# A change to a kernel

A Trainium2 kernel in raw Bass. Each change is traced through the code before it is run; then its result is given, and at the end why.

## The inputs

From the reference program:

~~~python
D_MODEL = 1024
BATCH = 1
SEQ = 256
DEPTH = 2
N_MIXERS = 2
NORM_EPS = 1e-6
GDN_K_HEADS = 8
GDN_V_HEADS = 16
GDN_HEAD_K = 128
GDN_HEAD_V = 128
GDN_CONV = 4
GDN_CHUNK = 64
GDN_QK = GDN_K_HEADS * GDN_HEAD_K
GDN_V = GDN_V_HEADS * GDN_HEAD_V
GDN_CONV_DIM = 2 * GDN_QK + GDN_V
GDN_PROJ = GDN_CONV_DIM + GDN_V + 2 * GDN_V_HEADS
SC_WIDTH = 2 * D_MODEL
SC_CONV = 3
SC_PROJ = 4 * SC_WIDTH
N_GDN_LAYERS = (DEPTH + 1) // 2
N_SC_LAYERS = DEPTH // 2
DEPTH_2 = 1
RET_HEADS = D_MODEL // 256
RET_QK_DIM = D_MODEL
RET_V_DIM = 2 * D_MODEL
RET_HEAD_QK = RET_QK_DIM // RET_HEADS
RET_HEAD_V = RET_V_DIM // RET_HEADS
RET_CHUNK = 128
ROPE_BASE = 10000.0
GN_EPS = 1e-5
CONV_DIM = D_MODEL
CONV_WIDTH = 31
LN_EPS = 1e-5
RMS_EPS = 1e-6
IN_SPLITS = (RET_QK_DIM, RET_QK_DIM, RET_V_DIM, RET_V_DIM, CONV_DIM, CONV_DIM, CONV_DIM, D_MODEL, D_MODEL)
IN_WIDTH = sum(IN_SPLITS)
_drawn_inputs = setup_inputs
def setup_inputs(seed=0):
    out = dict(first_inputs(seed))
    for name, value in second_inputs(seed + 1).items():
        if name != "x":
            out[name + "_2"] = value
    return out
def setup_inputs(seed=0):
    import zlib
    import numpy as np
    out = dict(_drawn_inputs(seed))
    spreads = {}
    factors = {'b_ada_2': 4.65,
     'pre_norm_g_2': 8.0,
     'conv_b_2': 23.637,
     'conv_ln_g_2': 8.0,
     'conv_ln_b_2': 42.948,
     'post_norm_g_2': 8.0}
    for name, (base, spread) in spreads.items():
        noise = np.random.default_rng([zlib.crc32(name.encode()), seed]).standard_normal(out[name].shape)
        drawn = base * np.exp(spread * noise) if base else spread * noise
        out[name] = __import__('jax').numpy.asarray(drawn.astype(out[name].dtype))
    for name, factor in factors.items():
        out[name] = (out[name] * factor).astype(out[name].dtype)
    return out
~~~

## The kernel

This version passes the check below. Parts that the changes do not touch are left out, as marked.

~~~python
import math
from contextlib import ExitStack
import numpy as np
import concourse.bass as bass
from concourse import mybir
F32 = mybir.dt.float32
F32R = mybir.dt.float32r
I32 = mybir.dt.int32
ACT = mybir.ActivationFunctionType
ALU = mybir.AluOpType
AX_X = mybir.AxisListType.X
P = 128
SEQ = 256
NT = SEQ // P
D = 1024
KT = D // P
KH2 = KT // 2
ROPE_BASE = 10000.0
RMS_EPS = 1e-6
# ... lines 20 to 27 left out
RH, RDK, RDV = 4, 256, 512
# ... lines 29 to 43 left out
CC = 256
RING = 4
PHASES = [("qkv", 16), ("z", 8), ("gdn_out", 8), ("sc_in", 32), ("sc_out", 8), ("glu", 8), ("qk", 8), ("v", 8),
          ("zret", 8), ("zconv", 4), ("gates", 8), ("ret_out", 8), ("conv_out", 4), ("w_out", 4)]
# ... lines 48 to 53 stand in the diff
FIRST = {}
COUNT = dict(PHASES)
_g = 0
for _n, _c in PHASES:
    FIRST[_n] = _g
# ... lines 59 to 80 left out
def build(nc, x_in, pre_norm_w, post_norm_w, gdn_w_in, gdn_conv_w, gdn_A_log, gdn_dt_bias, gdn_norm_w, gdn_w_out,
# ... lines 82 to 84 left out
    with ctx:
# ... lines 86 to 90 left out
        def at(name, offset, shape, dt=F32):
            return nc.alloc_sbuf_tensor_at(name, shape, dt, offset=offset)
# ... lines 93 to 102 left out
        K = 1024
        o_raw = top[0]
        raw = [new(f"w_raw{s}", [P, KT, CC]) for s in range(RING)]
        w_hi = [new(f"w_hi{s}", [P, KH2, CC], F32R) for s in range(4)]
        w_lo = [new(f"w_lo{s}", [P, KH2, CC], F32R) for s in range(4)]
        x = new("x", [P, NT, D])
        o_hT, o_yT, o_ada, o_ar = room(16 * K), room(32 * K), room(8 * K), room(64 * K)
        hT = at("hT", o_hT, [P, KT, 2, SEQ], F32R)
        hT_hi, hT_lo = hT[:, :, 0, :], hT[:, :, 1, :]
# ... lines 112 to 117 left out
        row = at("row", o_row, [P, D])
# ... lines 119 to 132 left out
        ss, ms, part, rstd, yss = new("ss", [P, 4]), new("ms", [P, 4]), new("part", [P, 4]), new("rstd", [P, 4]), new("yss", [P, NT, D // CW2])
        o_ss, o_rs = new("o_ss", [P, NT, VH]), new("o_rs", [P, NT, VH])
        freq = new("freq", [P, 1])
        gst, gmv, grs, gnm = new("gst", [P, NT, 6]), new("gmv", [P, NT, 2]), new("grs", [P, NT]), new("gnm", [P, NT])
# ... lines 137 to 143 stand in the diff
        G = at("G", o_ar + 32 * K, [P, VH, SEQ])
        kept = zo[:, :, 3 * CW2:4 * CW2].rearrange("p t (u e n) -> p t u e n", u=2, e=2)
        PT = at("PT", o_ar + 48 * K, [P, NT, VH, P])
        cacc = [at(f"cacc{s}", o_yT + (24 + 2 * s) * K, [P, 2, SEQ]) for s in range(2)]
        sq = [at(f"sq{s}", o_yT + (28 + 2 * s) * K, [P, 2, SEQ]) for s in range(2)]
        ba_raw = at("ba_raw", o_ar + 32 * K, [P, KT, P])
        ba_hi = at("ba_hi", o_ar + 36 * K, [P, KT, P], F32R)
        ba_lo = at("ba_lo", o_ar + 40 * K, [P, KT, P], F32R)
# ... lines 152 to 158 left out
        S = [qkvT[:, 0:VH, 0:P], S1[:, :, :]]
# ... lines 160 to 165 left out
        kdec, R, U, V, s1 = (at(n, o_hT + 2 * s * K, [P, HG, P]) for s, n in enumerate(("kdec", "R", "U", "V", "s1")))
# ... lines 167 to 187 left out
        glu, rp1, rp2 = (at(n, o_t + 2 * s * K, [P, 2, SEQ]) for s, n in enumerate(("glu", "rp1", "rp2")))
# ... lines 189 to 195 left out
        decay = at("decay", o_ada, [P, RH, 3 * P])
        trig = at("trig", o_ada + 6 * K, [P, 2, SEQ])
        pos_i = at("pos_i", o_ar + 28 * K, [P, SEQ], I32)
# ... lines 199 to 204 left out
        raw_ready = [sem(f"raw_ready{s}") for s in range(RING)]
        hi_ready, lo_ready = sem("hi_ready"), sem("lo_ready")
        half_done = sem("half_done")
# ... lines 208 to 211 left out
        vecs_loaded, small_loaded, ba_loaded, rope_loaded = (
            sem(n) for n in ("vecs_loaded", "small_loaded", "ba_loaded", "rope_loaded"))
        row_loaded, decay_loaded, cleared, padded = (
            sem(n) for n in ("row_loaded", "decay_loaded", "cleared", "padded"))
        small_turned, small_ready = sem("small_turned"), sem("small_ready")
        pre_ss, pre_rstd, xn_ready = sem("pre_ss"), sem("pre_rstd"), sem("xn_ready")
        turned, hx_ready, hhi_ready, h_ready = (
            sem(n) for n in ("turned", "hx_ready", "hhi_ready", "h_ready"))
        y_ready, post_rstd = sem("y_ready"), sem("post_rstd")
        x_ready = sem("x_ready")
# ... lines 222 to 284 left out
        def tokens(t):
            return slice(t * P, (t + 1) * P)
        def block_of(t, k):
            return bank(4 + 2 * t + k // 4, P)[:, k % 4, :]
        def sums_of(t):
            return psum[:, 2 + 2 * t, 0:CC]
        def turned_by(n, t, k):
            return KT // 2 + KT // 2 * (n - 1) + 2 * t + k // KH2 + 1
        def highs_by(n, t, k):
            return KT + 2 * KT * (n - 1) + (KT + (2 if n == 2 else 0)) * t + k + 1
# ... lines 295 to 311 left out
        def _(sp):
# ... lines 313 to 316 left out
            def chunk(g, slot, src, wait=True):
                if wait:
                    sp.wait_ge(lo_ready, g * 2 - 2 * (RING - 1))
                o = raw[slot][:, :, :] if src.shape[-1] == CC else wide(raw[slot])
                sp.dma_start(o, src).then_inc(raw_ready[slot], 16)
            def phase(name, where, with_ada=False, start=0, of=cols):
                g0 = FIRST[name]
                def step(i):
                    for j in range(4):
# ... lines 326 to 328 left out
                        if with_ada and j < ADA:
                            if not isinstance(i, int):
                                sp.wait_ge(ada_used, i * ADA + (j + 1))
# ... lines 332 to 337 stand in the diff
                        step(i)
                else:
                    step(start)
# ... lines 341 to 348 left out
            sp.dma_start(raw[0][:, 0:KH2, :], qkv_cols(0)[:, 0:KH2, :]).then_inc(half_loaded, 16)
            sp.dma_start(vecs[:, 0, :], gdn_conv_w[0].rearrange("j (n p) -> (j n) p", p=P)).then_inc(taps_loaded, 16)
            sp.dma_start(raw[0][:, KH2:KT, :], qkv_cols(0)[:, KH2:KT, :]).then_inc(raw_ready[0], 16)
# ... lines 352 to 419 left out
            def four_pieces(w):
                return lambda i, j: (w, j * (KH2 * P), i * CW2)
            for j in (0, 1, 3, 2):
# ... lines 423 to 426 left out
                chunk(FIRST["gdn_out"] + j, j, wide_cols(gdn_w_out[0], j * (KH2 * P), 0))
            sp.dma_start(row[:, :], post_norm_w[0:1, :].to_broadcast([P, D])).then_inc(row_loaded, 16)
# ... lines 429 to 438 stand in the diff
            phase("glu", lambda i, j: (win, 0, i * 512 + ((o_uv if j % 2 else o_ug) + j // 2 * CC)))
            sp.wait_ge(x_ready, 2 * NT * OUT_PIECES)
            sp.dma_start(row[:, :], post_norm_g_2[0:1, :].to_broadcast([P, D])).then_inc(row_loaded, 16)
            phase("qk", lambda i, j: (win, 0, i * 1024 + (o_k + j * CC)))
            phase("v", two_pieces(win, o_v), of=wide_cols)
            phase("zret", two_pieces(win, o_zr), of=wide_cols)
            phase("zconv", lambda i, j: (win, 0, o_zc + j * CC))
# ... lines 446 to 449 left out
            for t in range(NT):
                for q in range(OUT_PIECES):
                    c = slice(q * D // OUT_PIECES, (q + 1) * D // OUT_PIECES)
                    sp.wait_ge(x_ready, (2 * NT + t) * OUT_PIECES + q + 1)
                    sp.dma_start(out[0, t * P:(t + 1) * P, c], x[:, t, c]).then_inc(out_done, 16)
            sp.wait_ge(out_done, 16 * NT * OUT_PIECES)
        VECS, SMALL = 16 * 9, 16 * 5
        @block.tensor
        def _(pe):
# ... lines 459 to 462 left out
            def first_chunk(g, o):
                pe.wait_ge(bank_free, g + 1)
                for h in range(2):
                    pe.wait_ge(*((hi_ready, h + 1) if h else (quarter_hi, 1)))
                    for k in range(h * KH2, (h + 1) * KH2):
                        if k == 2:
                            pe.wait_ge(hi_ready, 1)
                        pe.wait_ge(hhi_ready, k + 1)
                        for m in range(2):
                            pe.matmul(o[:, m, :], w_hi[h][:, k % KH2, m * P:(m + 1) * P], hT_hi[:, k, :], start=k == 0 and m == 0, stop=False,
                                      skip_group_check=True)
                    pe.wait_ge(lo_ready, h + 1)
# ... lines 475 to 477 left out
                    for k in range(h * KH2, (h + 1) * KH2):
                        if k % 2 == 0:
                            pe.wait_ge(h_ready, k // 2 + 1)
                        for m in range(2):
                            mm = pe.matmul(o[:, m, :], w_hi[h][:, k % KH2, m * P:(m + 1) * P], hT_lo[:, k, :], start=False, stop=k == KT - 1,
                                           skip_group_check=True)
                    mm.then_inc(half_done, 1)
            def turn_block(n, t):
                for k in range(KT):
                    if k % KH2 == 0:
                        pe.wait_ge(xn_ready, (NT * n + t) * 2 + k // KH2 + 1)
# ... lines 489 to 520 stand in the diff
            def turn_back(n, o):
                for t in range(NT):
                    pe.wait_ge(tok_copied, NT * (n - 1) + t + 1)
                    for m in range(2):
                        mm = pe.transpose(o[:, m, tokens(t)], tok[:, t, m * P:(m + 1) * P], ident)
                mm.then_inc(half_done, 1)
            def chunk(i, g0, j, a_hi, a_lo, midway=None):
                o = bank(j)
                pe.wait_ge(bank_free, i * 4 + (g0 + j + 1))
                for h in range(2):
                    s = j % 2 * 2 + h
                    pe.wait_ge(hi_ready, i * 8 + (2 * (g0 + j) + h + 1))
# ... lines 533 to 540 left out
                    pe.wait_ge(lo_ready, i * 8 + (2 * (g0 + j) + h + 1))
                    for m in range(2):
                        mine = slice(m * P, (m + 1) * P)
                        for k in range(KH2):
                            ka = h * KH2 + k
                            mm = pe.matmul(o[:, m, :], w_lo[s][:, k, mine], a_hi[:, ka, :], start=False, stop=ka == KT - 1, skip_group_check=True)
                    mm.then_inc(half_done, 1)
            def chunk_apart(i, g0, j, midway=None):
# ... lines 549 to 561 stand in the diff
                            ka = h * KH2 + k
                            mm = pe.matmul(o, w_lo[s][:, k, mine], hT_hi[:, ka, :], start=False, stop=ka == KT - 1, skip_group_check=True)
                    mm.then_inc(half_done, 1)
            def wide_hi(g, h, m, b, a_hi, a_lo, k, start):
                s, mine = g % 2 * 2 + h, slice(m * P, (m + 1) * P)
                for e in range(2):
                    ka = k + 2 * h + e
                    pe.matmul(psum[:, b + m, :], a_hi[:, ka, mine], wide(w_hi[s])[:, e, :], start=start and h == 0 and e == 0, stop=False, skip_group_check=True)
# ... lines 570 to 576 left out
            def wide_half(g, h, b, a_hi, a_lo, k, start, stop, operand=None):
                if operand is not None:
                    pe.wait_ge(operand[0], operand[1] + k // 2 + h + 1)
                pe.wait_ge(hi_ready, 2 * g + h + 1)
                for m in range(NT):
                    wide_hi(g, h, m, b, a_hi, a_lo, k, start)
                pe.wait_ge(lo_ready, 2 * g + h + 1)
# ... lines 584 to 586 left out
            def wide_last(g, b, a_hi, a_lo, k, operand=None):
                for m in range(NT):
                    for h in range(2):
                        if m == 0:
                            if operand is not None:
                                pe.wait_ge(operand[0], operand[1] + k // 2 + h + 1)
                            pe.wait_ge(hi_ready, 2 * g + h + 1)
                        wide_hi(g, h, m, b, a_hi, a_lo, k, False)
                        if m == 0:
                            pe.wait_ge(lo_ready, 2 * g + h + 1)
# ... lines 597 to 614 left out
            def wide_blocks(g, b, a_hi, a_lo, k, between=None):
                for m in range(NT):
                    for c in range(2):
                        for h in range(2):
                            if m == 0:
                                pe.wait_ge(hi_ready, 2 * (g + c) + h + 1)
                            wide_hi(g + c, h, m, b, a_hi, a_lo, k + c * KH2, False)
                            if m == 0:
                                pe.wait_ge(lo_ready, 2 * (g + c) + h + 1)
# ... lines 624 to 642 left out
            def phase(name, a_hi, a_lo, beside=None, first=None, midway=None):
# ... lines 644 to 646 left out
                def step(i):
                    for j in range(4):
                        ahead = isinstance(i, int) and i == 0
# ... lines 650 to 668 left out
            def keep_clock(times):
                for _ in range(times):
                    pe.matmul(bank(1, P)[:, 0:C_LOW + 1, :], ident, const[:, 0:C_LOW + 1, :], start=True, stop=True)
# ... lines 672 to 811 left out
            def apply(p, stage):
# ... lines 813 to 817 left out
                if stage == 1:
                    pe.wait_ge(s6_ready, GROUPS.index((p, 0)) + 1)
# ... lines 820 to 822 left out
                    if p == 1:
                        pe.wait_ge(bank_free, 4 + FIRST["gdn_out"])
# ... lines 825 to 840 left out
                if stage == 4:
                    pe.wait_ge(s6_ready, GROUPS.index((p, 1)) + 1)
# ... lines 843 to 859 left out
            for r in range(ROUNDS):
                if r < 8:
                    level5_w(r)
                if r < 4:
                    g, h, m = FIRST["z"] + Z_AHEAD, r // 2, r % 2
                    pe.wait_ge(lo_ready, 2 * g + h + 1)
# ... lines 866 to 880 left out
                        turn_y(p)
                if r >= OUT_FROM:
                    c, h = (r - OUT_FROM) // 2, (r - OUT_FROM) % 2
# ... lines 884 to 890 stand in the diff
                pe.wait_ge(ada_used, MOD_PARTS)
                pe.wait_ge(bank_free, 4 + FIRST["sc_out"] + 4)
                for q in range(P // BS):
# ... lines 894 to 900 stand in the diff
                    pe.wait_ge(gate_diag, 1)
                    for k in range(KT):
                        mm = pe.matmul(bank(4 + k // 4, P)[:, k % 4, :], ones, gdiag[:, k, :], start=True, stop=True)
                    mm.then_inc(gate_row, 1)
            phase("glu", hT_hi, hT_lo, beside=gate_rows, midway=lambda: turn_back(2, bank(0)))
            phase("qk", hT_hi, hT_lo)
# ... lines 907 to 982 left out
        def _(act):
            def split_hi(g0, i, j, h):
                if isinstance(i, int) and g0 + 4 * i + j >= CHUNKS:
                    return
                slot = j % RING
                if h == 0 and (g0, i, j) != (0, 0, 0):
                    act.wait_ge(raw_ready[slot], i * 16 + 16 * ((g0 + j) // RING + 1))
                act.wait_ge(half_done, i * 8 + (2 * (g0 + j) + h + 1))
                act.activation(w_hi[j % 2 * 2 + h][:, :, :], raw[slot][:, h * KH2:(h + 1) * KH2, :], ACT.Copy).then_inc(hi_ready, 1)
# ... lines 992 to 1007 stand in the diff
                            each(i, j, i * 8 + (2 * (g0 + j) + 6))
                if unroll:
                    for i in range(COUNT[name] // 4):
                        step(i)
                elif apart:
                    step(0)
                    with act.Fori(1, COUNT[name] // 4) as i:
                        step(i)
                else:
                    loop(act, COUNT[name] // 4, step)
            def x_square(n, t, q):
# ... lines 1019 to 1021 left out
                else:
                    act.wait_ge(x_ready, (NT * (n - 1) + t) * OUT_PIECES + q + 1)
                act.activation(junk[:, t, c], x[:, t, c], ACT.Square, scale=D ** -0.5, accum_out=ss[:, 2 * t + q:2 * t + q + 1]).then_inc(pre_ss, 1)
            def x_root(n, t):
                act.wait_ge(pre_ss, (NT * n + t) * 2 + 2)
                act.wait_ge(pre_rstd, (NT * n + t) * 2 + 1)
                act.activation(ms[:, t:t + 1], ss[:, 2 * t + 1:2 * t + 2], ACT.Sqrt, bias=part[:, t:t + 1]).then_inc(pre_std, 1)
# ... lines 1029 to 1035 stand in the diff
                act.wait_ge(small_turned, 1)
                act.activation(gain1[:, :], psum[:, 2, 0:2 * KT], ACT.Copy).then_inc(small_ready, 1)
                act.wait_ge(half_loaded, 16)
                act.wait_ge(half_done, 1)
                act.activation(w_hi[0][:, 0:2, :], raw[0][:, 0:2, :], ACT.Copy).then_inc(quarter_hi, 1)
                act.wait_ge(small_ready, 1)
                for kp in range(KT // 2):
                    act.wait_ge(turned, kp + 1)
                    for k in (2 * kp, 2 * kp + 1):
                        act.activation(hT_hi[:, k, :], bank(4 + kp)[:, k % 2, :], ACT.Copy, scale=gain(k)).then_inc(hhi_ready, 1)
                    if kp == KT // 4 - 1:
                        act.wait_ge(raw_ready[0], 16)
                        act.wait_ge(hi_ready, 1)
                        split_hi(0, 0, 0, 1)
                split_hi(0, 0, 1, 0)
            def block_norms(n, g, gain, shift=None):
                def highs(t, ks):
                    for k in ks:
                        act.wait_ge(turned, turned_by(n, t, k))
                        if shift is None:
                            act.activation(hT_hi[:, k, tokens(t)], block_of(t, k), ACT.Copy, scale=gain(k)).then_inc(hhi_ready, 1)
                        else:
                            act.activation(hT_hi[:, k, tokens(t)], block_of(t, k), ACT.Identity, scale=gain(k), bias=shift(k)).then_inc(hhi_ready, 1)
                    if shift is not None and ks[-1] == KT - 1:
                        for k in (KT - 2, KT - 1):
                            act.activation(hx[:, k, tokens(t)], block_of(t, k), ACT.Identity, scale=gain(k), bias=shift(k)).then_inc(hhi_ready, 1)
                def copied(t):
                    act.wait_ge(block_done, 3 * (n - 1) + 2 + t)
                    act.activation(tok[:, t, :], sums_of(t), ACT.Copy).then_inc(tok_copied, 1)
# ... lines 1065 to 1078 stand in the diff
                                      accum_out=yss[:, t, block:block + 1])
            def y_root(t):
                return act.activation(ms[:, 2 + t:3 + t], yss[:, t, 1:2], ACT.Sqrt, bias=part[:, 2 + t:3 + t]).then_inc(post_std, 1)
            def y_norm(n, name):
                mid, last = (COUNT[name] - 2 if n == 2 else COUNT[name] // 2 - 1), COUNT[name] - 1
                g0 = FIRST[name]
                def each(i, j, done):
# ... lines 1086 to 1090 left out
                    if c == last:
                        b = 2
                        act.wait_ge(block_done, 3 * n + 1)
                        y_square(n, b, 1, 0).then_inc(y_squared, 1)
                        act.wait_ge(y_squared, 4 * n + NT + 1)
# ... lines 1096 to 1106 stand in the diff
                        y_root(1)
                return each
            def col(v):
# ... lines 1110 to 1126 left out
            def exps(n):
                p, c = n // NT, n % NT
                if n in FALLS_ORDER:
                    act.wait_ge(fall_v_ready, FALLS_ORDER.index(n) + 1)
                else:
                    act.wait_ge(fall_ready, (3, 6, 7).index(n) + 1)
# ... lines 1133 to 1136 left out
            def keep_scores(n):
                act.wait_ge(kq_ready, n + 1)
                kq = psum[:, KEY_BANK[n], :].rearrange("p (e s n) -> p e s n", e=2, s=2)
                act.activation(kept[:, (n - LATE) // 2, (n - LATE) % 2, :, :], kq[:, :, 0, :], ACT.Copy).then_inc(e_ready, 1)
# ... lines 1141 to 1143 left out
            def squares(n):
# ... lines 1145 to 1148 left out
                act.activation(sq[n % 2][:, :, :], qkvT[:, 2 * QKV[n]:2 * QKV[n] + 2, :], ACT.Square).then_inc(sq_ready, 1)
            act.activation(warm[:, 0:1], eps_r[:, :], ACT.Silu)
            for c in range(COUNT["qkv"]):
# ... lines 1152 to 1166 left out
                if c == 11:
                    act.wait_ge(small_turned, 4)
                    act.activation(nbT[:, :], psum[0:NT * VH, 6, 0:P], ACT.Copy).then_inc(nbT_ready, 1)
                if c == 3:
# ... lines 1171 to 1176 left out
                    act.activation(gl[gr, :], gl[gr, :], ACT.Exp, scale=-1.0).then_inc(gate_a, 1)
# ... lines 1178 to 1229 left out
            def apply(p, stage):
# ... lines 1231 to 1249 left out
                if stage == 4:
                    act.wait_ge(vn_done, p + 1)
                    act.activation(V[:, :, :], b0, ACT.Copy).then_inc(vn_ready, 1)
                if stage == 5:
# ... lines 1254 to 1256 left out
                    act.activation(osq[1][:, :, :], qS[p % 2][:, :, :], ACT.Square).then_inc(osqb_ready, 1)
# ... lines 1258 to 1261 left out
            def turn_y(q):
                for kp in (2 * q, 2 * q + 1):
                    act.wait_ge(yT_turned, kp + 1)
                    act.activation(yT_hi[:, 2 * kp:2 * kp + 2, :], bank(2 + kp % 2), ACT.Copy, scale=nw_col[:, :]).then_inc(yhi_ready, 1)
            for r in range(ROUNDS):
                if r == 4:
                    act.wait_ge(pt_ready, NT * NPAIR)
                    act.wait_ge(half_done, 4 + 2 * FIRST["gdn_out"])
                    act.activation(zo[:, :, 3 * CW2:4 * CW2], psum[:, 4:6, :], ACT.Silu).then_inc(bank_free, 2)
# ... lines 1271 to 1288 left out
            def sc_each(i, j, done):
# ... lines 1290 to 1301 left out
                act.activation(sc_part[:, j % 2, :, :], psum[:, 2 * j:2 * j + 2, SEQ:2 * SEQ], ACT.Copy).then_inc(sc_act, 1)
                if j == 3:
# ... lines 1304 to 1306 left out
                    act.activation(yT_hi[:, bass.ds(i * 2, 2), :], sc_yz[:, :, :], ACT.Copy).then_inc(yhi_ready, 1)
# ... lines 1308 to 1315 left out
            chunks("sc_out", beside_sc_out, unroll=True, held=2)
            block_norms(2, FIRST["glu"], lambda k: gain2[:, k:k + 1], lambda k: mod[:, k:k + 1])
            def glu_each(i, j, done):
                if j % 2 == 0:
                    act.wait_ge(half_done, done)
                    act.activation((glu, rp1)[j // 2][:, :, :], bank(j), ACT.Sigmoid).then_inc(glu_ready, 1)
            chunks("glu", glu_each)
            chunks("qk")
            def tokens_out(dst, func):
                def each(i, j, done):
                    if j % 2:
                        act.wait_ge(half_done, done)
                        act.activation(dst[:, :, bass.ds(i * 1024 + j // 2 * CW2, CW2)], psum[:, j - 1:j + 1, :], func).then_inc(bank_free, 2)
# ... lines 1329 to 1336 left out
            def group_norm(h):
# ... lines 1338 to 1342 left out
                for t in range(NT):
# ... lines 1344 to 1346 left out
                    act.activation(og[t][:, :], psum[:, 4 + n % 4, :], ACT.Identity, scale=grs[:, t:t + 1], bias=gnm[:, t:t + 1]).then_inc(gn_ready, 1)
# ... lines 1348 to 1359 left out
            def split_two(q):
                for kp in (2 * q, 2 * q + 1):
# ... lines 1362 to 1364 left out
                    act.activation(yT_hi[:, 2 * kp:2 * kp + 2, :], bank(4 + kp % 4), ACT.Copy).then_inc(yhi_ready, 1)
# ... lines 1366 to 1368 left out
            def layer_norm(i, j, done):
                c = 4 * i + j
                if c == 1:
                    for q in range(KT // 2):
                        pair = slice(2 * q, 2 * q + 2)
                        act.wait_ge(xc_ready, q + 1)
                        act.activation(a2[:, pair, :], cv[:, pair, :], ACT.Square).then_inc(a2_ready, 1)
                if c == 3:
                    act.wait_ge(var_done, 1)
                    act.activation(lnm[:, 1, :], psum[:, 7, 0:SEQ], ACT.Sqrt, scale=1.0 / D, bias=eps_n[:, :]).then_inc(ln_step, 1)
# ... lines 1379 to 1383 left out
                if c in (5, 6):
                    for q in range(2 * (c - 5), 2 * (c - 4)):
                        pair = slice(2 * q, 2 * q + 2)
                        act.wait_ge(lnz_ready, q + 1)
                        act.activation(cT_hi[:, pair, :], cv[:, pair, :], ACT.Copy).then_inc(chi_ready, 1)
            chunks("ret_out", layer_norm, unroll=True)
            act.activation(warm[:, 1:2], eps_r[:, :], ACT.Sqrt)
            def merged_hi(b):
                for q in (2 * b, 2 * b + 1):
                    act.wait_ge(mg_turned, q + 1)
                    act.activation(hT_hi[:, 2 * q:2 * q + 2, :], bank(4 + q), ACT.Copy).then_inc(mhi_ready, 1)
# ... lines 1395 to 1403 left out
        def _(pool):
# ... lines 1405 to 1408 left out
            pool.tensor_scalar(keep[:, :], const[:, C_LOW, :], -1.0, 1.0, ALU.mult, ALU.add).then_inc(filled, 1)
# ... lines 1410 to 1420 left out
            pool.wait_ge(qkv_ready, COUNT["qkv"])
# ... lines 1422 to 1424 left out
            pool.wait_ge(lo_ready, 2 * (FIRST["z"] + 7))
# ... lines 1426 to 1428 left out
            for p in range(NPAIR):
                for n in {0: (4, 5), 1: (6, 7)}.get(p, ()):
                    mask(n)
                if p == 0:
                    pool.wait_ge(half_done, 4 + 2 * FIRST["gdn_out"])
# ... lines 1434 to 1448 left out
            pool.tensor_tensor(ln_sum[0][:, :, :], cv[:, 0:2, :], cv[:, 2:4, :], ALU.add).then_inc(ln_sum_step, 1)
            pool.wait_ge(ln_sum_step, 1)
            pool.wait_ge(cv_step, CW * 6)
            pool.tensor_tensor(ln_sum[0][:, :, :], ln_sum[0][:, :, :], cv[:, 4:6, :], ALU.add).then_inc(ln_sum_step, 1)
            pool.wait_ge(a2_ready, 2)
            pool.tensor_tensor(ln_sum[1][:, :, :], a2[:, 0:2, :], a2[:, 2:4, :], ALU.add).then_inc(ln_sum_step, 1)
            pool.wait_ge(ln_sum_step, 3)
            pool.wait_ge(a2_ready, 3)
            pool.tensor_tensor(ln_sum[1][:, :, :], ln_sum[1][:, :, :], a2[:, 4:6, :], ALU.add).then_inc(ln_sum_step, 1)
        @block.vector
        def _(dve):
            def part_lo(o, whole, hi):
                return dve.tensor_tensor(o, whole, hi.bitcast(F32), ALU.subtract)
            def split_lo(g0, i, j, h):
                if isinstance(i, int) and g0 + 4 * i + j >= CHUNKS:
                    return
# ... lines 1465 to 1470 stand in the diff
                if lead is not None:
                    lead()
                def step(i):
                    for j in range(4 if upto is None else min(4, upto - 4 * i)):
                        if sooner is not None:
                            sooner(j)
                        if not unroll or ahead <= 4 * i + j <= COUNT[name] - max(held, 1):
# ... lines 1478 to 1483 stand in the diff
                            each(i, j, i * 8 + (2 * (g0 + j) + 6))
                if unroll:
                    for i in range(COUNT[name] // 4):
                        step(i)
                elif apart:
                    step(0)
                    with dve.Fori(1, COUNT[name] // 4) as i:
                        step(i)
                elif before_last is not None:
                    loop(dve, COUNT[name] // 4 - 1, step)
                    before_last()
                    step(COUNT[name] // 4 - 1)
                else:
                    loop(dve, COUNT[name] // 4, step)
            def x_part(n, t):
                dve.wait_ge(pre_ss, (NT * n + t) * 2 + 1)
                dve.tensor_scalar(part[:, t:t + 1], ss[:, 2 * t:2 * t + 1], RMS_EPS, None, ALU.add).then_inc(pre_rstd, 1)
            def x_rstd(n, t):
                dve.wait_ge(pre_std, NT * n + t + 1)
                dve.reciprocal(rstd[:, t:t + 1], ms[:, t:t + 1]).then_inc(pre_rstd, 1)
            def normed(n, t):
                dve.wait_ge(pre_rstd, (NT * n + t) * 2 + 2)
                for q in range(2):
                    c = slice(q * CW2, (q + 1) * CW2)
                    dve.tensor_scalar(xn[:, t, c], x[:, t, c], rstd[:, t:t + 1], None, ALU.mult).then_inc(xn_ready, 1)
# ... lines 1509 to 1515 stand in the diff
                    c = slice(q * CW2, (q + 1) * CW2)
                    dve.tensor_scalar(xn[:, t, c], x[:, t, c], rstd[:, t:t + 1], None, ALU.mult).then_inc(xn_ready, 1)
                part_first(0)
                x_rstd(0, 0)
# ... lines 1520 to 1526 left out
                dve.tensor_copy(w_hi[0][:, 2:KH2, :], raw[0][:, 2:KH2, :]).then_inc(hi_ready, 1)
                dve.wait_ge(quarter_hi, 1)
                dve.wait_ge(hi_ready, 1)
                part_lo(w_lo[0][:, :, :], raw[0][:, 0:KH2, :], w_hi[0][:, :, :]).then_inc(lo_ready, 1)
                dve.wait_ge(small_ready, 1)
                for kp in range(KT // 2):
                    dve.wait_ge(hhi_ready, 2 * kp + 2)
                    for k in (2 * kp, 2 * kp + 1):
                        i = dve.scalar_tensor_tensor(out=hT_lo[:, k, :], in0=bank(4 + kp)[:, k % 2, :], scalar=gain(k),
                                                     in1=hT_hi[:, k, :].bitcast(F32), op0=ALU.mult, op1=ALU.subtract)
                    i.then_inc(h_ready, 1)
                    if kp == KT // 4 - 1:
# ... lines 1539 to 1568 stand in the diff
                dve.wait_ge(row_loaded, 16 * (n + 1))
                dve.wait_ge(y_squared, 4 * n + NT * block + t + 1)
                return dve.tensor_tensor(xn[:, t, columns], psum[:, b + t, :], row[:, columns], ALU.mult)
            def x_next(n, t, scaled):
# ... lines 1573 to 1576 left out
                for q in range(OUT_PIECES):
                    c = slice(q * D // OUT_PIECES, (q + 1) * D // OUT_PIECES)
                    dve.scalar_tensor_tensor(out=x[:, t, c], in0=xn[:, t, c], scalar=rstd[:, 2 + t:3 + t], in1=x[:, t, c],
                                             op0=ALU.mult, op1=ALU.add).then_inc(x_ready, 1)
            def y_norm(n, name, between=None):
                mid, last = (COUNT[name] - 2 if n == 2 else COUNT[name] // 2 - 1), COUNT[name] - 1
                g0 = FIRST[name]
                def each(i, j, done):
                    c = 4 * i + j
                    if c == mid:
                        y_piece(n, 0, 0, 0).then_inc(y_ready, 1)
                        y_piece(n, 0, 0, 1).then_inc(bank_free, COUNT[name] // 2)
                    if c == mid + 1:
                        dve.tensor_scalar(part[:, 2:2 + NT], yss[:, :, 0], RMS_EPS, None, ALU.add).then_inc(post_rstd, 1)
                    if c == last:
                        b = 2
# ... lines 1593 to 1605 stand in the diff
            def col(v, k):
                return par[:, 1, v + k:v + k + 1]
            dve.memset(eps_r[:, :], RMS_EPS)
# ... lines 1609 to 1946 left out
            def glu_each(i, j, done):
# ... lines 1948 to 2083 left out
def shape_constants():
# ... lines 2085 to 2091 left out
    for level in range(NLEV):
        b = 2 ** level
        same = (i[:, None] // (2 * b)) == (i[None, :] // (2 * b))
        low = same & (i[:, None] // b % 2 == 1) & (i[None, :] // b % 2 == 0)
# ... lines 2096 to 2102 left out
    decays = _np.zeros((P, RH, 3 * P), _np.float32)
# ... lines 2104 to 2125 left out
~~~

## The check

Each version is built for the chip and then run in the instruction-level simulator with its race detector on. The run must end, and the outputs must be finite and agree with the reference within bounds. A version can fail by a data race, a semaphore race, a deadlock, NaN or inf, wrong values, a read of memory that it has not written, or a refusal by the build. The simulator fills memory that was never written with NaN and refuses most reads of bytes that still belong to an earlier tile.

## Change 1, to the kernel above

~~~diff
--- before.py
+++ after.py
@@ -48,6 +48,7 @@
 ORDER = [name for name, _ in PHASES]
 READ_BY = {name: "act" if name in ("z", "v", "zret", "zconv", "gates") else "dve" for name in ORDER}
 DEEP = ("gdn_out", "sc_out", "ret_out")
+DEEP_NEXT = ("sc_in", "glu")
 CW2 = 2 * CC
 OUT_PIECES = 2
 HANDED = [name for before, name in zip(ORDER, ORDER[1:]) if READ_BY[name] != READ_BY[before]]
@@ -137,7 +138,9 @@
         xn = at("xn", o_ar, [P, NT, D])
         hx = at("hx", o_ar + 8 * K, [P, KT, SEQ])
         tok = at("tok", o_ar + 24 * K, [P, NT, CC])
-        junk = at("junk", o_ar + 8 * K, [P, NT, D])
+        junk0, junk = at("junk0", o_ar + 8 * K, [P, NT, D]), at("junk", o_ar + 56 * K, [P, NT, D])
+        first_hi = [at(f"first_hi{n}", o_ar + o * K, [P, KT, CC], F32R) for n, o in ((1, 8), (2, 44))]
+        first_lo = [at(f"first_lo{n}", o_ar + o * K, [P, KT, CC], F32R) for n, o in ((1, 16), (2, 36))]
         vecs = at("vecs", o_ada + 4 * K, [P, 4, P])
         qkvT = at("qkvT", o_ar, [P, 4 * KT, SEQ])
         zo = at("zo", o_ar + 32 * K, [P, NT, GV])
@@ -332,6 +335,10 @@
                             sp.dma_start(ada[j][:, :], w_ada_2[0][bass.ds(i * P, P), j * D:(j + 1) * D]).then_inc(ada_ready[j], 16)
                 if with_ada:
                     step(0)
+                    sp.wait_ge(x_ready, NT * OUT_PIECES)
+                    sp.dma_start(row[:, :], post_norm_w[1:2, :].to_broadcast([P, D])).then_inc(row_loaded, 16)
+                    sp.dma_start(decay[:, :, :], decays).then_inc(decay_loaded, 16)
+                    sp.dma_start(pos_i[:, :], positions_2.to_broadcast([P, SEQ])).then_inc(rope_loaded, 16)
                     start = 1
                 if COUNT[name] // 4 - start > 1:
                     with sp.Fori(start, COUNT[name] // 4) as i:
@@ -429,10 +436,6 @@
             phase("gdn_out", four_pieces(gdn_w_out[0]), start=1, of=wide_cols)
             sp.wait_ge(y_op_ready, KT)
             phase("sc_in", lambda i, j: (sc_w_in[0], 0, i * CC + (0, 2 * SCW, SCW, 3 * SCW)[j]), with_ada=True)
-            sp.wait_ge(x_ready, NT * OUT_PIECES)
-            sp.dma_start(row[:, :], post_norm_w[1:2, :].to_broadcast([P, D])).then_inc(row_loaded, 16)
-            sp.dma_start(decay[:, :, :], decays).then_inc(decay_loaded, 16)
-            sp.dma_start(pos_i[:, :], positions_2.to_broadcast([P, SEQ])).then_inc(rope_loaded, 16)
             phase("sc_out", four_pieces(sc_w_out[0]), of=wide_cols)
             win = w_in_2[0]
             o_k, o_v, o_zr, o_uv, o_ug, o_zc, o_g = 0, 2 * D, 4 * D, 6 * D, 7 * D, 8 * D, 9 * D
@@ -489,32 +492,36 @@
                     mm = pe.transpose(block_of(t, k), xn[:, t, k * P:(k + 1) * P], ident)
                     if k % KH2 == KH2 - 1:
                         mm.then_inc(turned, 1)
-            def first_tokens(n, g, fill):
+            def first_tokens(n, g):
+                w_high, w_low = first_hi[n - 1], first_lo[n - 1]
                 def high(t, h):
-                    s = g % 2 * 2 + h
                     pe.wait_ge(hi_ready, 2 * g + h + 1)
                     for k in range(h * KH2, (h + 1) * KH2):
                         pe.wait_ge(hhi_ready, highs_by(n, t, k))
-                        pe.matmul(sums_of(t), hT_hi[:, k, tokens(t)], w_hi[s][:, k % KH2, :], start=k == 0, stop=False, skip_group_check=True)
+                        pe.matmul(sums_of(t), hT_hi[:, k, tokens(t)], w_high[:, k, :], start=k == 0, stop=False, skip_group_check=True)
                     pe.wait_ge(lo_ready, 2 * g + h + 1)
                     for k in range(h * KH2, (h + 1) * KH2):
-                        pe.matmul(sums_of(t), hT_hi[:, k, tokens(t)], w_lo[s][:, k % KH2, :], start=False, stop=False, skip_group_check=True)
+                        pe.matmul(sums_of(t), hT_hi[:, k, tokens(t)], w_low[:, k, :], start=False, stop=False, skip_group_check=True)
                 def low(t, h):
-                    s = g % 2 * 2 + h
                     for k in range(h * KH2, (h + 1) * KH2):
                         if k % 2 == 0:
                             pe.wait_ge(h_ready, lows_by(n, t, k))
-                        mm = pe.matmul(sums_of(t), hT_lo[:, k, tokens(t)], w_hi[s][:, k % KH2, :], start=False, stop=k == KT - 1, skip_group_check=True)
+                        mm = pe.matmul(sums_of(t), hT_lo[:, k, tokens(t)], w_high[:, k, :], start=False, stop=k == KT - 1, skip_group_check=True)
                     return mm
                 turn_block(n, 0)
-                keep_clock(fill[0])
                 high(0, 0)
-                keep_clock(fill[1])
-                low(0, 0)
-                high(0, 1)
-                turn_block(n, 1)
+                if n == 1:
+                    high(0, 1)
+                    keep_clock(1)
+                    low(0, 0)
+                    turn_block(n, 1)
+                else:
+                    keep_clock(2)
+                    turn_block(n, 1)
+                    high(0, 1)
+                    low(0, 0)
+                high(1, 0)
                 low(0, 1).then_inc(block_done, 1)
-                high(1, 0)
                 high(1, 1)
                 low(1, 0).then_inc(half_done, 1)
                 low(1, 1).then_inc(block_done, 1)
@@ -549,13 +556,14 @@
                 pe.wait_ge(bank_free, i * 4 + (g0 + j + 1))
                 for h in range(2):
                     s = j % 2 * 2 + h
-                    pe.wait_ge(lo_ready, i * 8 + (2 * (g0 + j) + h + 1))
+                    pe.wait_ge(hi_ready, i * 8 + (2 * (g0 + j) + h + 1))
                     for m in range(2):
                         o, mine = psum[:, 2 * j + m, :], slice(m * P, (m + 1) * P)
                         for k in range(KH2):
                             pe.matmul(o, w_hi[s][:, k, mine], hT[:, h * KH2 + k, :, :], start=h == 0 and k == 0, stop=False, skip_group_check=True)
                     if midway is not None and h == 0:
                         midway()
+                    pe.wait_ge(lo_ready, i * 8 + (2 * (g0 + j) + h + 1))
                     for m in range(2):
                         o, mine = psum[:, 2 * j + m, 0:SEQ], slice(m * P, (m + 1) * P)
                         for k in range(KH2):
@@ -884,7 +892,7 @@
                     wide_half(FIRST["gdn_out"] + c, h, 0, yT_hi, yT_lo, c * KH2, c == 0, False, (y_op_ready, 0))
             wide_deep("gdn_out", yT_hi, yT_lo, (y_op_ready, 0), start=(ROUNDS - OUT_FROM) // 2)
             pe.wait_ge(bank_free, 4 + FIRST["gdn_out"] + 4)
-            first_tokens(1, FIRST["sc_in"], (1, 3))
+            first_tokens(1, FIRST["sc_in"])
             pe.wait_ge(tok_copied, 1)
             phase("sc_in", hT_hi, hT_lo, midway=lambda: turn_back(1, psum[:, 0:2, 0:SEQ]))
             def fold_modulation():
@@ -894,7 +902,7 @@
                     mm = pe.matmul(psum[q * BS:(q + 1) * BS, 0, 0:3 * KT], fold[:, :], mod_p[:, :, q], start=True, stop=True)
                 mm.then_inc(mod_done, 1)
             wide_deep("sc_out", yT_hi, yT_lo, (y_op_ready, KT), between=fold_modulation)
-            first_tokens(2, FIRST["glu"], (1, 3))
+            first_tokens(2, FIRST["glu"])
             def gate_rows(c):
                 if c == 4:
                     pe.wait_ge(hhi_ready, highs_by(2, 1, KT - 1) + 2)
@@ -992,16 +1000,25 @@
             def split_ahead(g0, i, j):
                 split_hi(g0, i, j + 1, 1)
                 split_hi(g0, i, j + 2, 0)
+            def split_first_hi(name):
+                g = FIRST[name]
+                act.wait_ge(raw_ready[g % RING], 16 * (g // RING + 1))
+                for h in range(2):
+                    ks = slice(h * KH2, (h + 1) * KH2)
+                    act.activation(first_hi[DEEP_NEXT.index(name)][:, ks, :], raw[g % RING][:, ks, :], ACT.Copy).then_inc(hi_ready, 1)
             def chunks(name, each=None, unroll=False, ahead=0, held=0, upto=None, sooner=None, apart=False):
                 g0 = FIRST[name]
                 def step(i):
                     for j in range(4 if upto is None else min(4, upto - 4 * i)):
                         if sooner is not None:
                             sooner(j)
-                        if not unroll or ahead <= 4 * i + j < COUNT[name] - held:
+                        if name in DEEP_NEXT and isinstance(i, int) and i == 0 and j == 0:
+                            split_hi(g0, i, j + 2, 0)
+                        elif not unroll or ahead <= 4 * i + j < COUNT[name] - held:
                             split_ahead(g0, i, j)
                         elif held and 4 * i + j == COUNT[name] - held:
                             split_hi(g0, i, j + 1, 1)
+                            split_first_hi(ORDER[ORDER.index(name) + 1])
                         if j == 0 and name in HANDED and READ_BY[name] == "act":
                             act.wait_ge(bank_free, 4 + g0)
                         if each is not None:
@@ -1029,7 +1046,7 @@
             def pre_norm(gain):
                 for t in range(NT):
                     act.wait_ge(x_loaded[t], 16)
-                    act.activation(junk[:, t, 0:CW2], x[:, t, 0:CW2], ACT.Square, scale=D ** -0.5, accum_out=ss[:, t:t + 1]).then_inc(pre_ss, 2)
+                    act.activation(junk0[:, t, 0:CW2], x[:, t, 0:CW2], ACT.Square, scale=D ** -0.5, accum_out=ss[:, t:t + 1]).then_inc(pre_ss, 2)
                     act.wait_ge(pre_ss, 2 * t + 2)
                     act.wait_ge(pre_rstd, 2 * t + 1)
                     act.activation(ms[:, t:t + 1], ss[:, t:t + 1], ACT.Sqrt, bias=part[:, t:t + 1]).then_inc(pre_std, 1)
@@ -1065,14 +1082,16 @@
                 if shift is not None:
                     act.wait_ge(mod_ready, 1)
                     act.wait_ge(gain2_ready, 1)
-                highs(0, range(KH2))
+                early = KT if n == 1 else KH2
+                highs(0, range(early))
                 for q in range(2):
                     x_square(n, 1, q)
                 x_root(n, 1)
-                highs(0, range(KH2, KT))
+                if early < KT:
+                    highs(0, range(early, KT))
                 highs(1, range(KT))
                 copied(0)
-                split_hi(g, 0, 1, 0)
+                split_hi(g, 0, 1, 1)
                 copied(1)
             def y_square(n, b, block, t):
                 return act.activation(junk[:, t, block * CW2:(block + 1) * CW2], psum[:, b + t, :], ACT.Square, scale=D ** -0.5,
@@ -1096,11 +1115,10 @@
                         act.wait_ge(post_rstd, 3 * n + 1)
                         y_root(0)
                         if n < 2:
-                            split_hi(g0 + COUNT[name], 0, 0, 0)
                             for q in range(2):
                                 x_square(n + 1, 0, q)
                             x_root(n + 1, 0)
-                            split_hi(g0 + COUNT[name], 0, 0, 1)
+                            split_hi(g0 + COUNT[name], 0, 1, 0)
                         act.wait_ge(half_done, done)
                         y_square(n, b, 1, 1).then_inc(y_squared, 1)
                         act.wait_ge(y_squared, 4 * n + NT + 2)
@@ -1465,6 +1483,13 @@
                 s = j % 2 * 2 + h
                 dve.wait_ge(hi_ready, i * 8 + (2 * (g0 + j) + h + 1))
                 part_lo(w_lo[s][:, :, :], raw[j % RING][:, h * KH2:(h + 1) * KH2, :], w_hi[s][:, :, :]).then_inc(lo_ready, 1)
+            def split_first_lo(name):
+                g = FIRST[name]
+                for h in range(2):
+                    ks = slice(h * KH2, (h + 1) * KH2)
+                    n = DEEP_NEXT.index(name)
+                    dve.wait_ge(hi_ready, 2 * g + h + 1)
+                    part_lo(first_lo[n][:, ks, :], raw[g % RING][:, ks, :], first_hi[n][:, ks, :]).then_inc(lo_ready, 1)
             def chunks(name, each=None, unroll=False, before_last=None, ahead=0, held=0, upto=None, lead=None, sooner=None,
                        apart=False):
                 g0 = FIRST[name]
@@ -1478,6 +1503,8 @@
                             split_lo(g0, i, j + 1, 1)
                             if not held or 4 * i + j < COUNT[name] - held:
                                 split_lo(g0, i, j + 2, 0)
+                            else:
+                                split_first_lo(ORDER[ORDER.index(name) + 1])
                         if j == 0 and name in HANDED and READ_BY[name] == "dve":
                             dve.wait_ge(bank_free, 4 + g0)
                         if each is not None:
@@ -1509,7 +1536,7 @@
             def pre_norm(gain, between):
                 def part_first(t):
                     dve.wait_ge(x_loaded[t], 16)
-                    dve.tensor_tensor_reduce(junk[:, t, CW2:D], x[:, t, CW2:D], x[:, t, CW2:D], 1.0 / D, RMS_EPS, ALU.mult, ALU.add,
+                    dve.tensor_tensor_reduce(junk0[:, t, CW2:D], x[:, t, CW2:D], x[:, t, CW2:D], 1.0 / D, RMS_EPS, ALU.mult, ALU.add,
                                              part[:, t:t + 1]).then_inc(pre_rstd, 1)
                 def normed_half(t, q):
                     dve.wait_ge(pre_rstd, 2 * t + 2)
@@ -1539,30 +1566,48 @@
                         split_lo(0, 0, 0, 1)
                 between()
             def block_norms(n, g, gain, shift=None):
-                def lows(t, h):
-                    ks = range(h * KH2, (h + 1) * KH2)
-                    if shift is None:
-                        dve.wait_ge(hhi_ready, highs_by(n, t, ks[-1]))
-                        for k in ks:
-                            i = dve.scalar_tensor_tensor(out=hT_lo[:, k, tokens(t)], in0=block_of(t, k), scalar=gain(k),
-                                                         in1=hT_hi[:, k, tokens(t)].bitcast(F32), op0=ALU.mult, op1=ALU.subtract)
-                            if k % 2:
-                                i.then_inc(h_ready, 1)
-                        return
-                    dve.wait_ge(hhi_ready, highs_by(n, t, ks[-1]) + 2 * h)
-                    for k in ks[:KH2 - 2 * h]:
+                def lows(t, ks):
+                    for k in ks:
+                        i = dve.scalar_tensor_tensor(out=hT_lo[:, k, tokens(t)], in0=block_of(t, k), scalar=gain(k),
+                                                     in1=hT_hi[:, k, tokens(t)].bitcast(F32), op0=ALU.mult, op1=ALU.subtract)
+                        if k % 2:
+                            i.then_inc(h_ready, 1)
+                def highs_done(t, h):
+                    dve.wait_ge(hhi_ready, highs_by(n, t, h * KH2 + KH2 - 1) + (2 * h if shift is not None else 0))
+                def shifted(t, ks):
+                    for k in ks:
                         i = dve.tensor_scalar(hx[:, k, tokens(t)], block_of(t, k), gain(k), shift(k), ALU.mult, ALU.add)
-                    i.then_inc(hx_ready, 1)
+                    return i
+                def shifted_low(t, h):
                     dve.wait_ge(hx_ready, 2 * t + h + 1)
                     four = slice(h * KH2, (h + 1) * KH2)
                     part_lo(hT_lo[:, four, tokens(t)], hx[:, four, tokens(t)], hT_hi[:, four, tokens(t)]).then_inc(h_ready, 2)
-                x_part(n, 1)
-                lows(0, 0)
-                x_rstd(n, 1)
-                normed(n, 1)
-                lows(0, 1)
-                for h in range(2):
-                    lows(1, h)
+                highs_done(0, 0)
+                if shift is None:
+                    lows(0, range(KH2))
+                    x_part(n, 1)
+                    highs_done(0, 1)
+                    lows(0, range(KH2, KH2 + 2))
+                    x_rstd(n, 1)
+                    normed(n, 1)
+                    lows(0, range(KH2 + 2, KT))
+                    for h in range(2):
+                        highs_done(1, h)
+                        lows(1, range(h * KH2, (h + 1) * KH2))
+                else:
+                    shifted(0, (0,))
+                    x_part(n, 1)
+                    shifted(0, range(1, KH2)).then_inc(hx_ready, 1)
+                    x_rstd(n, 1)
+                    normed(n, 1)
+                    shifted_low(0, 0)
+                    highs_done(0, 1)
+                    shifted(0, range(KH2, KT - 2)).then_inc(hx_ready, 1)
+                    shifted_low(0, 1)
+                    for h in range(2):
+                        highs_done(1, h)
+                        shifted(1, range(h * KH2, (h + 1) * KH2 - 2 * h)).then_inc(hx_ready, 1)
+                        shifted_low(1, h)
                 split_lo(g, 0, 1, 0)
             def y_piece(n, b, block, t):
                 columns = slice(block * CW2, (block + 1) * CW2)
@@ -1593,13 +1638,11 @@
                         y_piece(n, b, 1, 0).then_inc(y_ready, 1)
                         x_next(n, 0, (y_ready, 2 * n + 2))
                         if n < 2:
-                            split_lo(g0 + COUNT[name], 0, 0, 0)
                             x_part(n + 1, 0)
                             if between is not None:
                                 between()
                             x_rstd(n + 1, 0)
                             normed(n + 1, 0)
-                            split_lo(g0 + COUNT[name], 0, 0, 1)
                         y_piece(n, b, 1, 1).then_inc(bank_free, COUNT[name] // 2)
                         x_next(n, 1, (bank_free, 4 + g0 + COUNT[name]))
                 return each
~~~

### Trace

1. The hunks, in order.
- `DEEP_NEXT = ("sc_in", "glu")` is new.
- `junk` moves to `o_ar + 56K`, and `junk0` keeps 8K. `first_hi` and `first_lo` are new, 8 KiB each: pair 1 at 8..16K and 16..24K, pair 2 at 44..52K and 36..44K.
- SP's row, decay and pos_i loads move to just after `step(0)` of sc_in.
- `first_tokens` reads the new weights and has a new order.
- `chunk_apart` waits `hi_ready` first and `lo_ready` later. Both callers drop the fill argument.
- ACT gets `split_first_hi` and a special case in `chunks`. `junk0` goes into pre_norm. `block_norms` and `y_norm` split chunk 1 instead of chunk 0.
- DVE gets `split_first_lo`, a rewritten `block_norms`, and a `y_norm` without chunk 0 splits.

2. Chunk numbers. qkv 16, z 8 and gdn_out 8 give FIRST["sc_in"] = 32. Then sc_in 32 and sc_out 8 give FIRST["glu"] = 72. Both are multiples of 4, so both use raw slot 0. `split_first_hi` waits 16*(32//4+1) = 144 and 16*19 = 304, the same values as `split_hi` at j = 0.

3. Is `hi_ready` still raised in chunk order? With held = 2 (printed for sc_out; gdn_out's ACT call is left out), c = 5 splits half 0 of local chunk 7. c = 6 splits half 1 of chunk 7, then both halves of the next phase's chunk 0.
- `y_norm` at the last chunk then does `split_hi(g0 + COUNT[name], 0, 1, 0)`.
- `block_norms` does `split_hi(g, 0, 1, 1)`.
- The new branch at i = 0, j = 0 does chunk 2 half 0, and j = 1 does chunk 2 half 1 and chunk 3 half 0.
For sc_in this gives 65, 66, 67, 68, 69, 70, 71, each once.

4. That holds only if i is a Python int on the first trip. `chunks("glu", glu_each)` has neither unroll nor apart and runs `loop(act, 2, step)`. The body of `loop` is left out. If it were dynamic for two trips, chunk 1 half 1 would be split twice. PE's `ahead = isinstance(i, int) and i == 0` shows that a first trip with an int exists, at least on PE. The printed lines leave this open, with no contradiction.

5. DVE order. At c = 6 the bound COUNT - max(held, 1) admits the step. It does `split_lo(.., j + 1, 1)`, then `split_first_lo`, since 6 < 6 is false. `block_norms` ends with chunk 1 half 0, and the next `chunks` at j = 0 does chunk 1 half 1 and chunk 2 half 0. `lo_ready` runs 65, 66, 67, 68, 69: consistent with ACT.

6. Does ACT's wait on raw slot 0 at c = 6 deadlock? SP issues chunk 32 after `lo_ready` 58, which is chunk 28 split, or gdn_out local 4. That split lies before c = 6. SP also waits `y_op_ready` KT, which gdn_out's block 0 needs as well. Closed. Chunk 36 reloads slot 0 after `lo_ready` 66, so both first halves have been read.

7. Does the early split of chunk 1 half 0 in `y_norm` stall? It waits half_done 2g+3, the first half of the preceding chunk. That comes from PE's last wide pass, which waits on `hi_ready` and `lo_ready` of chunks already split. ACT waits half_done 2g+4 a few lines later anyway, so nothing circular appears.

8. PSUM in `first_tokens`. `sums_of(0)` is bank 2 and `sums_of(1)` is bank 4. `block_of(0, 0..3)` also lies in bank 4, and `block_of(1, ..)` in banks 6 and 7. May `high(1, 0)` start on bank 4 now that it comes before `low(0, 1)`? In both branches `low(0, 0)` precedes it and waits `h_ready` for t = 0, k = 0..3. For n = 1 each pair's increment follows DVE's read of the block. For n = 2 `shifted_low(0, 0)` increments after `hx_ready`, so after those reads. ACT's reads are covered by the `hhi_ready` waits in `high(0, 0)`. Blocks 4..7 lie in bank 5, which `high(1, 0)` leaves alone.

9. Bank 2 for `high(0, 0)`: the previous block's t = 0 is read by `y_piece(n, b, 1, 0)`, before `normed(n + 1, 0)` on DVE, and `turn_block` waits `xn_ready`. ACT's square of it is signalled by `y_squared`, on which `y_piece` waits. `keep_clock` writes bank 1, as it did between these stages before.

10. Progress inside `block_norms`. For n = 1 ACT does all eight highs of t = 0, then x_square and x_root. DVE does lows 0..3, x_part, waits highs 4..7, lows 4 and 5, x_rstd, normed. PE does high(0,0), high(0,1), low(0,0), then `turn_block(1, 1)`, which waits that normed. Neither ACT nor DVE needs PE past `turn_block(1, 0)` until then. For n = 2 PE turns block 1 after high(0,0), and DVE reaches normed after highs 0..3 only. No cycle.

11. Counts for n = 2. `hx_ready` rises to 1 after k 1..3, 2 after k 4..5, then 3 and 4, matching 2t+h+1. `highs_done(t, 1)` adds 2, which covers ACT's two hx writes for k = 6 and 7. `h_ready` gains 2 per half, still t-major.

12. `chunk_apart` streams `hT[:, ka, :, :]`, hi and lo together. The dropped early `lo_ready` wait also implied that DVE had finished hT_lo. Is that lost? PE's own `low(1, 1)` waits `h_ready` up to the last pair, before the phase. Closed. w_lo is still read only after `lo_ready`. Banks 2 and 3 for chunk 1 are held by `tok_copied` 1 and the earlier bank_free wait. Banks 4 and 5 for chunk 2 come after `turn_back` has waited for the second copy.

13. half_done: `low(1, 0)` and the last transpose of `turn_back` give chunk 0 its two. block_done remains two per call, and `copied` waits 3(n-1)+2+t, unchanged.

14. Memory. first_hi1 and first_lo1 at 8..24K lie over qkvT, including S rows 8..15. They are written at c = 6, after `y_norm` at c = 3 has seen block 0 finished, which needs every yT operand, so the delta rule's reads are over. hx shares 8..16K but is used only for n = 2. `junk` at 56..64K lies on PT's t = 1 half, also finished by c = 3. tok at 24..26K and pos_i at 28..29K stay clear. For pair 2 at 36..52K, the sc-phase buffers are left out, as are the ret-phase tenants of 56..64K.

15. Moved SP loads: `x_ready` 4 comes from gdn_out's `x_next`, which needs no chunk past those issued in `step(0)`. row's last reader precedes it. decay goes over o_ada and pos_i over 28K earlier than before; their other tenants during sc_in are left out. Operands: first_hi is F32R like w_hi, with the same [P, 256] moving width, and each is written in full before its read.

16. Weighing: every printed count, bank and order closes. The open places are the unseen `loop` and unseen tenants. The riskiest new access is PE's start on bank 4 in `high(1, 0)`, closed by `pe.wait_ge(h_ready, lows_by(n, t, k))` in `low(0, 0)`. The forecast is a pass. If it fails, an overlap with an unseen tenant giving a data race would be likeliest.

Verdict before the run: it passes the check (chance of passing: 75 in 100).

### Result

The version failed with a data race.

~~~text
RaceCondition: Single-core race (core 0)
WRITE(w_hi3_56) without proper synchronization with prior op READ(w_hi3_56) which is DVE instruction #683, but this WRITE is only synchronized with DVE instructions through #680.
Prior Instruction I-8344 : DVE TensorTensor wait:S[hi_ready]>=148 out=[dt.float32r@w_lo3_60_set:[[1024, 128], [1, 1024]]] in=[dt.float32@w_raw1_50_set+1024:[[2048, 128], [1, 1024]], dt.float32@w_hi3_56_set:[[1024, 128], [1, 1024]]] op=AluOpType.subtract  update:S[lo_ready]++1
Current Instruction I-6653 : ACT Activation wait:S[half_done]>=R[Activation_tmp_6650] out=[dt.float32r@w_hi3_56_set:[[1024, 128], [1, 1024]]] in=[dt.float32@w_raw1_50_set+1024:[[2048, 128], [1, 1024]], 0, 1, 0] func=ActivationFunctionType.Copy  update:S[hi_ready]++1
~~~

## Trying a fix

Step 4 names it: the ACT write waits on a register, so glu's first trip is dynamic, and `w_hi3` from `raw1` (chunk 73, half 1) is rewritten while DVE's read at `hi_ready` 148 is unordered. The first trip needs a Python int; `unroll=True` supplies it without a one-trip `Fori`.

~~~diff
--- before.py
+++ after.py
@@ -1338,5 +1338,5 @@
                     act.wait_ge(half_done, done)
                     act.activation((glu, rp1)[j // 2][:, :, :], bank(j), ACT.Sigmoid).then_inc(glu_ready, 1)
-            chunks("glu", glu_each)
+            chunks("glu", glu_each, unroll=True)
             chunks("qk")
             def tokens_out(dst, func):
~~~

With i = 0 as an int, ACT skips the repeated half and goes on with chunk 74 half 0, so `hi_ready` reaches 149 once. Trip 1 takes `split_ahead` for all four chunks, since ahead and held are 0, and its counts equal the loop's. The remaining risk is a second fault in glu or later, such as an unseen tenant over `first_hi2`, `first_lo2` or the moved `junk`. A pass is more likely than not. Chance of passing: 83 in 100.

The patched version passed the check.

The run confirms that an integer first trip removes the duplicate split, and that nothing later in the check fails; it was not run on a chip. The patch cures the fault and adds no wait. It keeps every line of the change and gives up only ACT's dynamic loop for glu, now two traced trips. Leaving half 1 out of `block_norms` for n = 2 would also mend it, but would lose that early split.

## Why change 1 failed

The rule comes from the code: each half is split, and counted, once. Before the change `block_norms` did only half 0 of glu's chunk 1, so the same loop body split half 1 once.

By the code a chip would be harmed (not run): the duplicate raises `hi_ready` to 149, the value that chunk 2, half 0 waits for, so its readers may take stale `w_hi[0]`.

The trace in hindsight. Step 4 raised the exact fault, "chunk 1 half 1 would be split twice", and then dropped it with "The printed lines leave this open, with no contradiction". It leaned on PE's `ahead` test, which belongs to another engine's `phase`.

ACT's own `chunks` printed evidence against it. Beside `loop(act, COUNT[name] // 4, step)` stands an `apart` branch that does `step(0)` and then `act.Fori(1, ...)`. A separate peeled branch would have little purpose if `loop` already passed an int 0. The glu call gave neither `apart` nor `unroll`. SP's `if COUNT[name] // 4 - start > 1` also makes two trips dynamic. `loop`'s body was not printed, so this is no proof, but it made the race the likelier forecast.

Step 3's "each once" speaks of sc_in and holds there: the patched version changes only glu's call. The same count fails for glu, and step 16's "every printed count" with it. Step 1 misread one hunk: ACT's `block_norms` did not go from chunk 0 to chunk 1. It split chunk 1 already, half 0 before and half 1 after. Step 16 also guessed at an unseen tenant, which was not the cause.

To carry over. When a change adds a branch guarded by `isinstance(i, int)` inside a shared step function, check every caller for whether its first trip is traced with an int or a loop register. Then recount what the dynamic trip does on top of work moved ahead of the loop.
